# A change to a kernel

A Trainium2 kernel in raw Bass for eight cores. Each change is traced through the code before it is run; then its result is given, and at the end why.

## The inputs

From the reference program:

~~~python
D_MODEL = 2048
BATCH = 4
SEQ = 2048
DEPTH = 1
DEC_BATCH = 128
DEC_SEQ = 1
N_META = 16
D_SSD = D_MODEL
SSD_HEADDIM = 64
SSD_HEADS = D_SSD // SSD_HEADDIM
SSD_GROUPS = 4
SSD_STATE = 128
SSD_CONV = 4
D_SC = D_MODEL
SC_CONV = 3
CHUNK = 128
EPS = 1e-5
D_GN = SSD_GROUPS * SSD_STATE
D_XBC = D_SSD + 2 * D_GN
D_MIX = D_SSD + D_SC
SPLITS = (D_SSD, D_SSD + D_XBC, D_SSD + D_XBC + SSD_HEADS,
          D_SSD + D_XBC + SSD_HEADS + D_SC, D_SSD + D_XBC + SSD_HEADS + 2 * D_SC,
          D_SSD + D_XBC + SSD_HEADS + 3 * D_SC)
D_IN_PROJ = D_SSD + D_XBC + SSD_HEADS + 4 * D_SC
def setup_inputs(seed: int = 0) -> dict:
    key = jax.random.key(seed)
    ks = jax.random.split(key, 20)
    f32 = jnp.float32
    x_prompt = jax.random.normal(ks[0], (BATCH, SEQ, D_MODEL), f32)
    x_sample = jax.random.normal(ks[1], (DEC_BATCH, DEC_SEQ, D_MODEL), f32)
    state_ssm = 0.1 * jax.random.normal(ks[2], (DEPTH, DEC_BATCH, SSD_HEADS, SSD_HEADDIM, SSD_STATE), f32)
    state_ssd_conv = jax.random.normal(ks[3], (DEPTH, DEC_BATCH, SSD_CONV - 1, D_XBC), f32)
    state_short_conv = jax.random.normal(ks[4], (DEPTH, DEC_BATCH, SC_CONV - 1, D_SC), f32)
    meta_tokens = jax.random.normal(ks[5], (N_META, D_MODEL), f32)
    norm_w = 1.0 + 0.02 * jax.random.normal(ks[6], (DEPTH, D_MODEL), f32)
    w_in = jax.random.normal(ks[7], (DEPTH, D_MODEL, D_IN_PROJ), f32) * D_MODEL ** -0.5
    conv_ssd_w = jax.random.normal(ks[8], (DEPTH, SSD_CONV, D_XBC), f32) * SSD_CONV ** -0.5
    conv_ssd_b = 0.02 * jax.random.normal(ks[9], (DEPTH, D_XBC), f32)
    dt0 = jnp.exp(jax.random.uniform(ks[10], (DEPTH, SSD_HEADS), f32) * (math.log(0.1) - math.log(0.001)) + math.log(0.001))
    dt_bias = dt0 + jnp.log(-jnp.expm1(-dt0))
    a_log = jnp.log(jax.random.uniform(ks[11], (DEPTH, SSD_HEADS), f32, 1.0, 16.0))
    d_skip = 1.0 + 0.1 * jax.random.normal(ks[12], (DEPTH, SSD_HEADS), f32)
    ssd_norm_w = 1.0 + 0.02 * jax.random.normal(ks[13], (DEPTH, D_SSD), f32)
    conv_sc_w = jax.random.normal(ks[14], (DEPTH, SC_CONV, D_SC), f32) * SC_CONV ** -0.5
    sc_norm_w = 1.0 + 0.02 * jax.random.normal(ks[15], (DEPTH, D_SC), f32)
    w_out = jax.random.normal(ks[16], (DEPTH, D_MIX, D_MODEL), f32) * D_MIX ** -0.5
    final_norm_w = 1.0 + 0.02 * jax.random.normal(ks[17], (D_MODEL,), f32)
    return {"x_prompt": x_prompt, "x_sample": x_sample, "state_ssm": state_ssm,
            "state_ssd_conv": state_ssd_conv, "state_short_conv": state_short_conv,
            "meta_tokens": meta_tokens, "norm_w": norm_w, "w_in": w_in, "conv_ssd_w": conv_ssd_w,
            "conv_ssd_b": conv_ssd_b, "dt_bias": dt_bias, "a_log": a_log, "d_skip": d_skip,
            "ssd_norm_w": ssd_norm_w, "conv_sc_w": conv_sc_w, "sc_norm_w": sc_norm_w,
            "w_out": w_out, "final_norm_w": final_norm_w}
~~~

## The kernel

This version passes the check below. Parts that the changes do not touch are left out, as marked.

~~~python
import numpy as np
from contextlib import ExitStack
import concourse.bass as bass
import concourse.mybir as mybir
from concourse.bass_utils import run_bass_kernel_spmd
F32 = mybir.dt.float32
BF16 = mybir.dt.bfloat16
AF = mybir.ActivationFunctionType
ALU = mybir.AluOpType
AX = mybir.AxisListType
D = 2048
NE = 1056
HALO0, OWN0 = 16, 32
# ... lines 14 to 17 left out
HALVES = [(32, 544), (544, 1056)]
# ... lines 19 to 23 left out
        self.value, self.after = 0, {}
# ... lines 25 to 27 left out
        self.after[key] = self.value
# ... lines 29 to 32 left out
        self.after[key] = self.value
        return self.handle, 16
    def at(self, *key):
        return self.handle, (self.known[self.name][key] if self.known else 1)
# ... lines 37 to 52 left out
        for (c0, c1) in spans:
# ... lines 54 to 60 left out
def build(known=None):
# ... lines 62 to 88 left out
    JOBS, BLOCKS, OF_JOB, BANK_BEFORE, SLOT, SLOT_BEFORE = jobs_and_blocks()
    JP, JX, JZ, JS = 0, 20, 44, 60
# ... lines 91 to 93 left out
    with ExitStack() as es:
        E = es.enter_context
        def sig(name):
            s = Sig(E(nc.semaphore(name)), name, known)
            sigs[name] = s
            return s
        def sb(name, shape, dt):
            return E(nc.sbuf_tensor("s_" + name, shape, dt))
# ... lines 102 to 107 left out
        d_scr, d_copy, d_fin = sig("d_scr"), sig("d_copy"), sig("d_fin")
        d_rows = [sig("d_rows%d" % b) for b in range(2)]
        d_wout = [sig("d_wout%d" % b) for b in range(2)]
        d_res = [sig("d_res%d" % b) for b in range(9)]
        d_y = sig("d_y")
        bar = sig("bar")
# ... lines 114 to 119 stand in the diff
        pe_buf, act_buf, dve_buf = sig("pe_buf"), sig("act_buf"), sig("dve_buf")
        pe_rows, act_rows = sig("pe_rows"), sig("act_rows")
        pe_ssd, act_ssd, dve_ssd, pool_ssd = sig("pe_ssd"), sig("act_ssd"), sig("dve_ssd"), sig("pool_ssd")
        pe_smp, act_smp, dve_smp = sig("pe_smp"), sig("act_smp"), sig("dve_smp")
        pe_sum, act_sq = sig("pe_sum"), sig("act_sq")
# ... lines 125 to 136 left out
        post_t = sb("post", [128, 24, NE], BF16)
        post = [post_t[:, ct, :] for ct in range(24)]
# ... lines 139 to 142 left out
        gi = sb("gi", [128, 16896], BF16)
        gbc = gi[:, 0:4096].bitcast(F32)
        hnb = [gi[:, 12288 + 2048 * b:14336 + 2048 * b] for b in range(2)]
# ... lines 146 to 156 stand in the diff
        Sb = sb("Sb", [128, 2048], BF16)
        hnTP = post_t[:, 8:24, :]
        St = [post_t[:, 16 + 4 * k:20 + 4 * k, :].rearrange("p a b -> p (a b)").bitcast(F32)[:, 0:2048]
              .rearrange("p (j n) -> p j n", j=16) for k in range(2)]
        cm = sb("cm", [128, 512], F32)
# ... lines 162 to 171 stand in the diff
        dtb_bc, alog_bc = hvec[:, 0:32], hvec[:, 32:64]
        a_bc = sb("a_bc", [128, 32], F32)
        wdt = sb("wdt", [128, 16, 32], BF16)
        dtP = sb("dtP", [128, 8, 32], F32)
        dtaP = sb("dtaP", [128, 8, 32], F32)
        dtO, dtaO = dtP, dtaP
# ... lines 178 to 185 stand in the diff
        svraw = sb("svraw", [128, 16, 16, 3], F32)
        svacc = sb("svacc", [128, 48], F32)
        tsb = sb("tsb", [128, 16, 16], F32)
        xlastP = sb("xlastP", [128, 24, 3], F32)
# ... lines 190 to 196 stand in the diff
        rs16 = sb("rs16", [128, 2, 16], F32)
        smp_f = sb("smp_f", [128, 2048], F32)
        xin = [gi[:, 4096 + 4096 * b:8192 + 4096 * b].bitcast(F32) for b in range(2)] + [Sf, smp_f]
        BtokP = smp_f[:].bitcast(BF16).rearrange("p (c n) -> p c n", c=8)
        xddP = [post[4 + b][:, 0:1024] for b in range(2)]
        sxp = smp_f[:, 0:384].rearrange("p (a b) -> p a b", a=24)
        decx, dtx, xdts, ysT = [smp_f[:, 384 + 256 * i:640 + 256 * i].rearrange("p (a b) -> p a b", a=16) for i in range(4)]
# ... lines 204 to 215 left out
        def bank(i):
# ... lines 217 to 226 stand in the diff
            return cvec[:, 96 + ct:97 + ct]
# ... lines 228 to 299 left out
        def dt_pe(e, batch):
            src, tok0 = (hnTP, 0) if batch == "P" else (hnT, OWN0)
# ... lines 302 to 312 left out
        def dt_dve_sum(e, batch):
            e.wait_ge(*pe_dt.at(batch))
            e.wait_ge(*dve_init.at("a"))
            for n, (R, dt, dta, sums) in enumerate(dt_places(batch)):
                w = sums.shape[1]
                e.tensor_tensor(out=dt[0:R], in0=sums, in1=dtb_bc[0:R, :].unsqueeze(1).to_broadcast([R, w, 32]), op=ALU.add).then_inc(*dve_dt("sum", batch, n))
        def dt_act(e, batch):
            places = dt_places(batch)
            for n, (R, dt, dta, sums) in enumerate(places):
                e.wait_ge(*dve_dt.at("sum", batch, n))
                e.activation(out=dt[0:R], in_=dt[0:R], func=AF.Exp).then_inc(*act_dt("exp", batch, n))
            for n, (R, dt, dta, sums) in enumerate(places):
                e.wait_ge(*act_dt.at("exp", batch, n))
                e.activation(out=dt[0:R], in_=dt[0:R], func=AF.Ln, bias=1.0).then_inc(*act_dt("ln", batch, n))
        def dt_dve(e, batch):
            for n, (R, dt, dta, sums) in enumerate(dt_places(batch)):
                w = sums.shape[1]
                e.wait_ge(*act_dt.at("ln", batch, n))
                if batch == "P":
# ... lines 332 to 344 stand in the diff
                e.wait_ge(*pe_mm.at(OF_JOB[SLOT_BEFORE[j]][-1]))
            e.dma_start(out=Wp[:, 2048 * s:2048 * (s + 1)], in_=w_cols[col_tile(col)]).then_inc(*d_w[s].dma(j))
        def proj_steps_pe(e, n):
            j, kind, c0, c1, bk = BLOCKS[n]
            s, src = SLOT[j], (hnTP if kind == "P" else hnT)
# ... lines 350 to 378 left out
        def conv_evict_act(e, j, n):
            _, kind, c0, c1, bk = BLOCKS[n]
            rb, ct = j % 2, JOBS[j][1]
# ... lines 382 to 387 left out
        def conv_tap_act(e, j):
            ct, rb = JOBS[j][1], j % 2
# ... lines 390 to 460 left out
        def btok_act(e, j):
            e.wait_ge(*pe_pre.at("turned", j))
            e.copy(out=BtokP[:, :, 128 * j:128 * (j + 1)], in_=turned).then_inc(*act_pre("btok", j))
# ... lines 464 to 481 left out
        def first_act(e, j):
            ct = JOBS[j][1]
            e.wait_ge(*pe_pre.at("state", j))
            e.copy(out=Sf[:, 128 * ct:128 * (ct + 1)], in_=bank(5)[:, 0:128]).then_inc(*act_pre("first", j))
            if j == JX - 1:
                e.wait_ge(*act_pre.at("first", j))
                e.copy(out=Sb[:], in_=Sf[:]).then_inc(*act_pre("sb"))
        BUFS = [("x", scv[:, i, 1536 * h:1536 * (h + 1)], 12, i, h) for i in range(3) for h in range(2)]
        BUFS += [("v", ssc[:, i, :], 16, i, 0) for i in range(2)]
        def buffers_sp(e, r):
            kind, src, n, i, h = BUFS[r]
# ... lines 493 to 496 left out
            e.dma_start(out=xin[r % 2][0:16, 0:128 * n], in_=src).then_inc(*d_xin[r % 2].dma("buf", r))
# ... lines 498 to 500 left out
        def buffers_pe(e, r):
            kind, src, n, i, h = BUFS[r]
            pv = bank(7)[:, 0:16 * n].rearrange("p (j t) -> p j t", j=n)
            e.wait_ge(*d_xin[r % 2].at("buf", r))
            if r >= 1:
                e.wait_ge(*act_buf.at(r - 1))
            else:
                e.wait_ge(*dve_dt.at("sum", "O", 2))
            for j in range(n):
                ins = e.transpose(out=pv[:, j, :], in_=xin[r % 2][0:16, 128 * j:128 * (j + 1)], identity=identf[0:16, 0:16])
            ins.then_inc(*pe_buf(r))
        def buffers_act(e, r):
            kind, src, n, i, h = BUFS[r]
            pv = bank(7)[:, 0:16 * n].rearrange("p (j t) -> p j t", j=n)
            e.wait_ge(*pe_buf.at(r))
            if kind == "x":
                e.copy(out=sraw[:, 12 * h:12 * (h + 1), :, i], in_=pv).then_inc(*act_buf(r))
            else:
# ... lines 519 to 661 stand in the diff
            if i < 7:
                e.wait_ge(*dve_ssd.at("add", i, 3))
                e.copy(out=Sb[:], in_=Sf[:]).then_inc(*act_ssd("sb", i))
            yield
        def ssd_mt_dve(e, i, g):
            c0 = chunk(i)[0]
            ab = g % 2
# ... lines 669 to 729 stand in the diff
            for q in range(4):
                if q >= 2:
                    e.wait_ge(*act_ssd.at("fin", q - 2))
                for j in range(4 * q, 4 * q + 4):
                    ins = e.transpose(out=bank(5 + q % 2)[:, 128 * (j % 4):128 * (j % 4 + 1)], in_=Sf[:, 128 * j:128 * (j + 1)], identity=identf)
                ins.then_inc(*pe_ssd("fin", q))
        def fin_act(e):
            for q in range(4):
                e.wait_ge(*pe_ssd.at("fin", q))
                e.copy(out=stgf[:, 512 * q:512 * (q + 1)], in_=bank(5 + q % 2)).then_inc(*act_ssd("fin", q))
# ... lines 740 to 779 stand in the diff
            k = b % 2
# ... lines 781 to 786 left out
            e.dma_start(out=Bc[k], in_=scr[b:b + 1, :].to_broadcast([128, 1024])).then_inc(*d_bc[k].dma(b))
        def bctok_sp(e):
            e.wait_ge(*act_smp.at("bc", 1))
            e.dma_start(out=scr, in_=bctok[0:16, :]).then_inc(*d_scr.dma())
            e.wait_ge(*d_scr.at())
        def smp_sp(e):
            e.wait_ge(*dve_ssd.at("add", 7, 3))
# ... lines 794 to 822 left out
        def z_copy_act(e, n):
            j, kind, c0, c1, bk = BLOCKS[n]
# ... lines 825 to 838 left out
        def zn_act(e, k):
            if 0 <= k < 32:
                half, i = k // 16, k % 16
                c0, c1 = HALVES[half]
# ... lines 843 to 849 left out
        def zn_pe(e, k):
            if 0 <= k < 32:
                half, i = k // 16, k % 16
# ... lines 853 to 856 left out
        def zn_dve(e, k):
            if k in (15, 31):
                half = k // 16
                c0, c1 = 512 * half, 512 * (half + 1)
                e.wait_ge(*pe_zn.at(k))
                e.tensor_scalar(out=rstz[:, c0:c1], in0=bank(7), scalar1=1.0 / D, scalar2=EPS, op0=ALU.mult, op1=ALU.add).then_inc(*dve_zn("mean", half))
# ... lines 863 to 865 left out
            elif 38 <= k < 54:
                i = k - 38
                e.wait_ge(*dve_zn.at("rstd"))
                e.scalar_tensor_tensor(out=post[i][:, OWN0:NE], in0=post[i][:, OWN0:NE], scalar=cvec[:, 120 + i:121 + i],
                                       in1=rstz, op0=ALU.mult, op1=ALU.mult).then_inc(*dve_zn("tile", i))
        def sc_square_act(e, f):
            for half, (c0, c1) in enumerate(HALVES):
# ... lines 873 to 885 stand in the diff
                e.activation(out=acc[1][:, c0:c1], in_=acc[1][:, c0:c1], func=AF.Sqrt).then_inc(*act_norm("root", half))
        def sc_norm_dve(e):
            e.wait_ge(*dve_gate.at("sc", OF_JOB[JS + 63][2]))
            for half, (c0, c1) in enumerate(HALVES):
                e.wait_ge(*pe_sum.at(15, half))
                e.tensor_scalar(out=acc[1][:, c0:c1], in0=bank(5 + half), scalar1=1.0 / D, scalar2=EPS, op0=ALU.mult, op1=ALU.add).then_inc(*dve_norm("mean", half))
            for half, (c0, c1) in enumerate(HALVES):
                e.wait_ge(*act_norm.at("root", half))
                e.reciprocal(out=acc[1][:, c0:c1], in_=acc[1][:, c0:c1]).then_inc(*dve_norm("rstd", half))
        def sc_norm_tile_dve(e, f):
            if f == 0:
                e.wait_ge(*dve_norm.at("rstd", 1))
            e.scalar_tensor_tensor(out=ysc[f][:, OWN0:NE], in0=ysc[f][:, OWN0:NE], scalar=cvec[:, 184 + f:185 + f],
                                   in1=acc[1][:, OWN0:NE], op0=ALU.mult, op1=ALU.mult).then_inc(*dve_norm("tile", f))
        def c_act(e, j, n):
            _, kind, c0, c1, bk = BLOCKS[n]
# ... lines 902 to 909 left out
        def h_dve(e, j, n):
            _, kind, c0, c1, bk = BLOCKS[n]
# ... lines 912 to 1113 left out
            e.tensor_tensor(out=oa, in0=oa, in1=bank(n % 6)[0:R, 0:width], op=ALU.add).then_inc(*dve_out("sum", p, ti))
# ... lines 1115 to 1147 left out
        def tensor_program(e):
# ... lines 1149 to 1160 left out
            for j in range(2, JZ):
# ... lines 1162 to 1165 left out
                if j <= JX + 1:
                    turn_pe(e, j - 2)
                if 7 <= j <= JX + 2:
                    state_pe(e, j - 3)
                if 2 <= j <= 18 and j % 2 == 0:
# ... lines 1171 to 1181 stand in the diff
                        next(gate, None)
            fin_pe(e)
            for j in range(JS, JS + 64):
                for b, n in enumerate(OF_JOB[j]):
# ... lines 1186 to 1195 left out
        def scalar_program(e):
            e.wait_ge(*d_cm.at())
            e.copy(out=identb[:], in_=identf).then_inc(*act_init("consts"))
            for t in range(8):
                hn_act(e, t)
                if t:
                    hn_act_out(e, t - 1)
# ... lines 1203 to 1212 stand in the diff
                        dt_act(e, "P")
                    conv_evict_act(e, j, OF_JOB[j][1])
# ... lines 1215 to 1217 left out
                conv_tap_act(e, j)
                if j == 3:
# ... lines 1220 to 1246 stand in the diff
                    z_silu_act(e, 2 * i + 1)
# ... lines 1248 to 1276 left out
        def vector_program(e):
# ... lines 1278 to 1289 left out
            for j in range(JP, JZ):
# ... lines 1291 to 1296 left out
                if j == 26:
# ... lines 1298 to 1303 stand in the diff
            sconv_dve(e)
# ... lines 1305 to 1401 left out
    triL = np.triu(np.ones((128, 128), np.float32))
    triU = np.tril(np.ones((128, 128), np.float32), -1)
# ... lines 1404 to 1438 left out
        b, half = c // 2, c % 2
# ... lines 1440 to 1465 left out
        b, half = c // 2, c % 2
# ... lines 1467 to 1478 left out
~~~

## The check

Each version is built for the chip and then run in the instruction-level simulator with its race detector on. The run must end, and the outputs must be finite and agree with the reference within bounds. A version can fail by a data race, a semaphore race, a deadlock, NaN or inf, wrong values, a read of memory that it has not written, or a refusal by the build. The simulator fills memory that was never written with NaN and refuses most reads of bytes that still belong to an earlier tile.

## Change 1, to the kernel above

~~~diff
--- before.py
+++ after.py
@@ -114,6 +114,7 @@
         act_init, dve_init = sig("act_init"), sig("dve_init")
         act_hn, dve_hn, pe_tr = sig("act_hn"), sig("dve_hn"), sig("pe_tr")
         act_dt, dve_dt, pe_dt = sig("act_dt"), sig("dve_dt"), sig("pe_dt")
+        pe_sums, act_sums, dve_sums = sig("pe_sums"), sig("act_sums"), sig("dve_sums")
         pe_mm, act_ev, dve_ev = sig("pe_mm"), sig("act_ev"), sig("dve_ev")
         act_conv, dve_conv = sig("act_conv"), sig("dve_conv")
         pe_pre, act_pre, dve_pre = sig("pe_pre"), sig("act_pre"), sig("dve_pre")
@@ -146,11 +147,12 @@
         decT = [gi[:, 4160 + 1024 * b:5184 + 1024 * b].rearrange("p (r l) -> p r l", r=8) for b in range(2)]
         MT = [gi[:, 6208 + 1024 * b:7232 + 1024 * b].rearrange("p (r l) -> p r l", r=8) for b in range(2)]
         CTe = [gi[:, 512 * b:512 * (b + 1)].rearrange("p (r l) -> p r l", r=4) for b in range(4)]
-        CBm = gi[:, 9216:9728].rearrange("p (g l) -> p g l", g=4)
-        xdt = gi[:, 9728:11776]
-        xdd = gi[:, 11776:13824]
-        Btok = gi[:, 13824:14336]
-        zraw = [gi[:, 14336:16448].bitcast(F32), gi[:, 2048:4160].bitcast(F32)]
+        Eb = [gi[:, 8256 + 512 * b:8768 + 512 * b].rearrange("p (r l) -> p r l", r=4) for b in range(2)]
+        CBm = gi[:, 9280:9792].rearrange("p (g l) -> p g l", g=4)
+        xdt = gi[:, 9792:11840]
+        xdd = gi[:, 11840:13888]
+        Btok = gi[:, 13888:14400]
+        zraw = [gi[:, 14400:16512].bitcast(F32), gi[:, 2048:4160].bitcast(F32)]
         ysc_t = gi[:, 0:16896].rearrange("p (f t) -> p f t", f=16)
         ysc = [ysc_t[:, f, :] for f in range(16)]
         Sf = sb("Sf", [128, 2048], F32)
@@ -162,10 +164,9 @@
         identf, triL, triU, onesf = cm[:, 0:128], cm[:, 128:256], cm[:, 256:384], cm[:, 384:512]
         identb = sb("identb", [128, 128], BF16)
         onesb = sb("onesb", [128, 128], BF16)
-        triLb = sb("triLb", [128, 128], BF16)
-        dth_all = sb("dth_all", [128, 8, 2, 32], BF16)
-        penb = sb("penb", [128, 128], BF16)
-        negacs = sb("negacs", [128, 32], F32)
+        negacs = sb("negacs", [128, 8, 32], F32)
+        halo_f = sb("halo_f", [128, 2, 32], F32)
+        sel3 = sb("sel3", [96, 32], BF16)
         sq16 = sb("sq16", [128, 2, 16, 16], F32)
         cvec = sb("cvec", [128, 216], F32)
         hvec = sb("hvec", [128, 128], F32)
@@ -178,8 +179,6 @@
         dtH = sb("dtH", [16, 2, 32], F32)
         dtS = sb("dtS", [16, 2, 32], F32)
         sm = sb("sm", [128, 8, 32], F32)
-        eacs = sb("eacs", [128, 32], BF16)
-        eacsT = sb("eacsT", [32, 128], BF16)
         ss = sb("ss", [128, 8], F32)
         sxraw = sb("sxraw", [128, 24, 16], F32)
         sraw = gi[:, 12288:15360].bitcast(F32).rearrange("p (a b c) -> p a b c", a=24, b=16)
@@ -190,7 +189,10 @@
         xlastE = sb("xlastE", [128, 24, 3], F32)
         vlast = sb("vlast", [128, 16, 2], F32)
         szs = sb("szs", [128, 16, 16], F32)
-        sqb = [sb("sqb%d" % b, [128, 512], BF16) for b in range(2)]
+        sq_b = sb("sq_b", [128, 1024], BF16)
+        sqb = [sq_b[:, 512 * b:512 * (b + 1)] for b in range(2)]
+        acsT3 = sq_b[0:96, :].rearrange("p (c l) -> p c l", c=8)
+        cd_all = tsb[:].rearrange("p a b -> p (a b)").rearrange("p (c h) -> p c h", c=8)
         dAT = sb("dAT", [32, 2, 16], F32)
         ysn = sb("ysn", [128, 32, 16], BF16)
         junk = sb("junk", [128, 128], F32)
@@ -217,10 +219,8 @@
             return ps[:, 512 * i:512 * (i + 1)]
         def bank_bf(i):
             return ps[:, 512 * i:512 * (i + 1)].bitcast(BF16)
-        b1bf = bank_bf(1)
         xtok_ps = ps[:, 1024:2048].bitcast(BF16).rearrange("p (c t) -> p c t", c=16)
-        btok_ps = bank_bf(0)[:, 0:512].rearrange("p (g t) -> p g t", g=4)
-        sm_ps = bank(1)[:, 128:224]
+        btok_ps = bank_bf(1)[:, 0:512].rearrange("p (g t) -> p g t", g=4)
         def cw(i, ct):
             return cvec[:, 24 * i + ct:24 * i + ct + 1]
         def cb_(ct):
@@ -332,13 +332,51 @@
                     e.tensor_scalar(out=dt[0:R], in0=dt[0:R], scalar1=hvec[:, 64:65], scalar2=None, op0=ALU.mult).then_inc(*dve_dt("mask"))
                     e.wait_ge(*dve_dt.at("mask"))
                 e.tensor_tensor(out=dta[0:R], in0=dt[0:R], in1=a_bc[0:R, :].unsqueeze(1).to_broadcast([R, w, 32]), op=ALU.mult).then_inc(*dve_dt("dta", batch, n))
-            if batch == "O":
-                e.wait_ge(*dve_dt.at("dta", "O", 0))
-                e.tensor_copy(out=dth_all[:, :, 0, :], in_=dtaO[:]).then_inc(*dve_dt("high"))
-                e.wait_ge(*dve_dt.at("high"))
-                e.tensor_copy(out=sm[:], in_=dth_all[:, :, 0, :]).then_inc(*dve_dt("high32"))
-                e.wait_ge(*dve_dt.at("high32"))
-                e.tensor_tensor(out=dth_all[:, :, 1, :], in0=dtaO[:], in1=sm[:], op=ALU.subtract).then_inc(*dve_dt("low"))
+        acs3 = gi[:, 4096:4864].rearrange("p (c r) -> p c r", c=8)
+        acr = gi[:, 5120:5632].bitcast(F32).rearrange("p (c h) -> p c h", c=8)
+        sums7 = bank(7)[:, 0:256].rearrange("p (c h) -> p c h", c=8)
+        def sums_pe(e, part):
+            flat = dtaO[:].rearrange("p c h -> p (c h)")
+            if part == 0:
+                e.wait_ge(*dve_dt.at("dta", "O", 2))
+                e.matmul(bank(7)[:, 0:256], lhsT=triU, rhs=flat, start=True, stop=True)
+                e.matmul(bank(7)[:, 256:512], lhsT=onesf, rhs=flat, start=True, stop=True).then_inc(*pe_sums(part))
+            elif part == 1:
+                e.wait_ge(*act_sums.at("total"))
+                e.matmul(bank(7)[:, 0:256], lhsT=triL, rhs=flat, start=True, stop=True)
+                e.matmul(bank(7)[0:16, 256:288], lhsT=triU[0:16, 0:16], rhs=dtH[:, 1, :], start=True, stop=True)
+                e.matmul(bank(7)[:, 288:320], lhsT=onesf[0:16, :], rhs=dtH[:, 1, :], start=True, stop=True).then_inc(*pe_sums(part))
+            else:
+                e.wait_ge(*dve_sums.at("low"))
+                e.wait_ge(*act_sums.at("htotal"))
+                for c in range(8):
+                    ins = e.transpose(out=bank_bf(7)[0:96, 128 * c:128 * (c + 1)], in_=acs3[:, c, :], identity=identb[:])
+                ins.then_inc(*pe_sums(part))
+        def sums_act(e, part):
+            e.wait_ge(*pe_sums.at(part))
+            if part == 0:
+                e.activation(out=sm[:], in_=sums7, func=AF.Exp).then_inc(*act_sums("end"))
+                e.activation(out=cd_all, in_=bank(7)[:, 256:512].rearrange("p (c h) -> p c h", c=8), func=AF.Exp).then_inc(*act_sums("total"))
+            elif part == 1:
+                e.activation(out=negacs[:], in_=sums7, func=AF.Copy, scale=-1.0).then_inc(*act_sums("negacs"))
+                e.activation(out=halo_f[0:16, 0, :], in_=bank(7)[0:16, 256:288], func=AF.Exp).then_inc(*act_sums("hend"))
+                e.activation(out=halo_f[:, 1, :], in_=bank(7)[:, 288:320], func=AF.Exp).then_inc(*act_sums("htotal"))
+            else:
+                e.copy(out=acsT3, in_=bank_bf(7)[0:96, :].rearrange("p (c l) -> p c l", c=8)).then_inc(*act_sums("acsT3"))
+        def sums_dve(e, part):
+            if part == 0:
+                e.wait_ge(*act_sums.at("end"))
+                e.tensor_tensor(out=sm[:], in0=sm[:], in1=dtO[:], op=ALU.mult).then_inc(*dve_sums("w2"))
+            else:
+                e.wait_ge(*act_sums.at("htotal"))
+                e.tensor_tensor(out=halo_f[0:16, 0, :], in0=halo_f[0:16, 0, :], in1=dtH[:, 0, :], op=ALU.mult).then_inc(*dve_sums("hw2"))
+                e.tensor_scalar(out=acr, in0=negacs[:], scalar1=-1.0, scalar2=None, op0=ALU.mult).then_inc(*dve_sums("acs"))
+                for k, name in enumerate(("high", "mid", "low")):
+                    e.wait_ge(*dve_sums.at("acs" if k == 0 else "rest%d" % k))
+                    e.tensor_copy(out=acs3[:, :, 32 * k:32 * k + 32], in_=acr).then_inc(*dve_sums(name))
+                    if k < 2:
+                        e.wait_ge(*dve_sums.at(name))
+                        e.tensor_tensor(out=acr, in0=acr, in1=acs3[:, :, 32 * k:32 * k + 32], op=ALU.subtract).then_inc(*dve_sums("rest%d" % (k + 1)))
         def w_pool(e, j):
             s, col = SLOT[j], JOBS[j][2]
             if SLOT_BEFORE[j] is not None:
@@ -519,143 +557,111 @@
                 e.copy(out=svraw[:, :, :, i], in_=pv).then_inc(*act_buf(r))
         def chunk(i):
             if i < 0:
-                return HALO0, 16, dtH[:, 0, :], dtH[:, 1, :]
-            return OWN0 + 128 * i, 128, dtO[:, i, :], dtaO[:, i, :]
-        def quarter(g, hh):
-            qq = 2 * g + hh
-            return qq % 4, (0 if qq % 2 == 0 else 2), (1 if qq % 2 == 0 else 3)
+                return HALO0, 16, dtH[:, 0, :], halo_f[0:16, 0, :], halo_f[:, 1, :]
+            return OWN0 + 128 * i, 128, dtO[:, i, :], sm[:, i, :], cd_all[:, i, :]
+        STATE_BANK = (0, 1, 4, 5)
         def ssd_seg_pe(e, i, g):
-            dth = dth_all[:, i, :, :]
-            for r in range(8):
-                h = 8 * g + r
-                outp = bank(4 + r // 4)[:, 128 * (r % 4):128 * (r % 4 + 1)]
-                if r % 4 == 0:
-                    if g == 0 and i >= 0:
-                        e.wait_ge(*dve_ssd.at("add", i - 1, 3))
-                    if g >= 1:
-                        e.wait_ge(*act_ssd.at("dec", i, g - 1, r // 4))
-                for hl in range(2):
-                    e.matmul(outp, lhsT=dth[:, hl, h:h + 1].to_broadcast([128, 128]), rhs=triLb[:], start=(hl == 0), stop=False)
-                ins = e.matmul(outp, lhsT=identb[:], rhs=penb[:], start=False, stop=True)
-                if r % 4 == 3:
-                    ins.then_inc(*pe_ssd("seg", i, g, r // 4))
-        def ssd_cte_pe(e, i, g):
-            for hh in range(2):
-                cbi, eb, yb = quarter(g, hh)
-                if (g, hh) == (0, 0):
-                    e.wait_ge(*act_ssd.at("btok", i))
-                if (g, hh) == (0, 1):
-                    e.wait_ge(*dve_ssd.at("xdt", i))
-                if g >= 1:
-                    e.wait_ge(*dve_ssd.at("cte", i, g - 1, hh))
-                for r4 in range(4):
-                    h = 8 * g + 4 * hh + r4
-                    ins = e.matmul(bank(eb)[:, 128 * r4:128 * (r4 + 1)], lhsT=identb[0:32, h:h + 1].to_broadcast([32, 128]),
-                                   rhs=eacsT[:], start=True, stop=True)
-                ins.then_inc(*pe_ssd("e", i, g, hh))
+            for half in range(2):
+                if g == 0 and i == 0:
+                    e.wait_ge(*act_sums.at("acsT3"))
+                if g == 0:
+                    e.wait_ge(*dve_ssd.at("add", i - 1, 2 + half))
+                else:
+                    e.wait_ge(*act_ssd.at("dec", i, g - 1, half))
+                for r in range(4):
+                    h = 8 * g + 4 * half + r
+                    ins = e.matmul(bank(4 + half)[:, 128 * r:128 * (r + 1)], lhsT=sel3[:, h:h + 1].to_broadcast([96, 128]),
+                                   rhs=acsT3[:, i, :], start=True, stop=True)
+                ins.then_inc(*pe_ssd("seg", i, g, half))
         def ssd_y_pe(e, i, g):
             ab = g % 2
             e.wait_ge(*dve_ssd.at("mt", i, g))
             for hh in range(2):
-                cbi, eb, yb = quarter(g, hh)
+                q = 2 * g + hh
                 e.wait_ge(*dve_ssd.at("cte", i, g, hh))
                 if g >= 1:
                     e.wait_ge(*dve_ssd.at("y", i, g - 1, hh))
+                elif hh == 0:
+                    e.wait_ge(*dve_ssd.at("cbm", i))
+                else:
+                    e.wait_ge(*act_ssd.at("btok", i))
                 for t2 in range(2):
                     tt = 2 * hh + t2
-                    yps = bank(yb)[:, 128 * t2:128 * (t2 + 1)]
+                    yps = bank(hh)[:, 128 * t2:128 * (t2 + 1)]
                     for hp in range(2):
                         r = 2 * tt + hp
                         h = 8 * g + r
                         e.matmul(yps[64 * hp:64 * hp + 64, :], lhsT=xdt[:, 64 * h:64 * h + 64], rhs=MT[ab][:, r, :], start=True, stop=False)
-                        ins = e.matmul(yps[64 * hp:64 * hp + 64, :], lhsT=Sb[:, 64 * h:64 * h + 64], rhs=CTe[cbi][:, r - 4 * hh, :], start=False, stop=True)
+                        ins = e.matmul(yps[64 * hp:64 * hp + 64, :], lhsT=Sb[:, 64 * h:64 * h + 64], rhs=CTe[q % 4][:, r - 4 * hh, :], start=False, stop=True)
                 ins.then_inc(*pe_ssd("y", i, g, hh))
+        def ssd_xtok_pe(e, i):
+            c0, L = chunk(i)[0:2]
+            if i >= 0:
+                e.wait_ge(*dve_ssd.at("xdd" if i == 0 else "xdt", i - 1))
+            for ct in range(16):
+                ins = e.transpose(out=xtok_ps[0:L, ct, :], in_=post[ct][:, c0:c0 + L], identity=identb[:])
+            ins.then_inc(*pe_ssd("xtok", i))
         def ssd_pe(e, i):
-            c0, L, dt_ap, dta_ap = chunk(i)
+            c0, L = chunk(i)[0:2]
             with_y = i >= 0
-            if i >= 0:
-                e.wait_ge(*dve_ssd.at("add", i - 1, 3))
-                e.wait_ge(*act_ssd.at("btok", i - 1))
-            e.matmul(sm_ps[0:L, 0:32], lhsT=triU[0:L, 0:L], rhs=dta_ap, start=True, stop=True)
-            ins = e.matmul(sm_ps[:, 32:64], lhsT=onesf[0:L, :], rhs=dta_ap, start=True, stop=True)
-            if with_y:
-                ins = e.matmul(sm_ps[0:L, 64:96], lhsT=triL[0:L, 0:L], rhs=dta_ap, start=True, stop=True)
-            ins.then_inc(*pe_ssd("sums", i))
-            if with_y:
+            if i < 0:
+                ssd_xtok_pe(e, i)
+            else:
+                e.wait_ge(*dve_ssd.at("add", i - 1, 0))
                 for g in range(4):
                     ins = e.matmul(bank(0)[:, 128 * g:128 * (g + 1)], lhsT=post[16 + g][:, c0:c0 + 128],
                                    rhs=post[20 + g][:, c0:c0 + 128], start=True, stop=True)
                 ins.then_inc(*pe_ssd("cb", i))
-            for ct in range(16):
-                ins = e.transpose(out=xtok_ps[0:L, ct, :], in_=post[ct][:, c0:c0 + L], identity=identb[:])
-            ins.then_inc(*pe_ssd("xtok", i))
-            yield 4
-            if with_y:
-                e.wait_ge(*act_ssd.at("negacs", i))
-                e.transpose(out=b1bf[0:32, 0:128], in_=eacs[:], identity=identb[:]).then_inc(*pe_ssd("eacst", i))
-                e.wait_ge(*dve_ssd.at("cbm", i))
+                e.wait_ge(*dve_ssd.at("add", i - 1, 1))
             for g in range(4):
                 ins = e.transpose(out=btok_ps[0:L, g, :], in_=post[16 + g][:, c0:c0 + L], identity=identb[:])
             ins.then_inc(*pe_ssd("btok", i))
-            yield 0
+            yield 4
             if with_y:
                 ssd_seg_pe(e, i, 0)
                 ssd_seg_pe(e, i, 1)
                 yield 4
-                e.wait_ge(*act_ssd.at("eacst", i))
-                ssd_cte_pe(e, i, 0)
+                ssd_y_pe(e, i, 0)
                 ssd_seg_pe(e, i, 2)
                 yield 4
-                ssd_cte_pe(e, i, 1)
-                ssd_y_pe(e, i, 0)
-                yield 4
+                ssd_y_pe(e, i, 1)
                 ssd_seg_pe(e, i, 3)
-                ssd_cte_pe(e, i, 2)
-                yield 0
-                ssd_y_pe(e, i, 1)
-                ssd_cte_pe(e, i, 3)
                 yield 4
                 ssd_y_pe(e, i, 2)
                 ssd_y_pe(e, i, 3)
-                yield 0
-                e.wait_ge(*dve_ssd.at("y", i, 3, 1))
+                yield 4
             e.wait_ge(*act_ssd.at("btok", i))
+            if i < 7:
+                ssd_xtok_pe(e, i + 1)
             e.wait_ge(*dve_ssd.at("xdd", i))
             for g in range(4):
-                e.matmul(bank(2 + g), lhsT=Btok[0:L, 128 * g:128 * (g + 1)], rhs=xdd[0:L, 512 * g:512 * (g + 1)],
+                if with_y and g < 2:
+                    e.wait_ge(*dve_ssd.at("y", i, 3, g))
+                if with_y and g >= 2:
+                    e.wait_ge(*act_ssd.at("dec", i, 3, g - 2))
+                e.matmul(bank(STATE_BANK[g]), lhsT=Btok[0:L, 128 * g:128 * (g + 1)], rhs=xdd[0:L, 512 * g:512 * (g + 1)],
                          start=True, stop=True).then_inc(*pe_ssd("state", i, g))
             yield 4
         def ssd_dec_act(e, i, g):
             ab = g % 2
-            for r in range(8):
-                h = 8 * g + r
-                if r % 4 == 0:
-                    e.wait_ge(*pe_ssd.at("seg", i, g, r // 4))
-                    if r == 0 and g >= 2:
-                        e.wait_ge(*dve_ssd.at("mt", i, g - 2))
-                ins = e.activation(out=decT[ab][:, r, :], in_=bank(4 + r // 4)[:, 128 * (r % 4):128 * (r % 4 + 1)],
-                                   func=AF.Exp, bias=negacs[:, h:h + 1])
-                if r % 4 == 3:
-                    ins.then_inc(*act_ssd("dec", i, g, r // 4))
+            for half in range(2):
+                e.wait_ge(*pe_ssd.at("seg", i, g, half))
+                if g >= 1:
+                    e.wait_ge(*dve_ssd.at("cte", i, g - 1, half))
+                e.activation(out=Eb[half], in_=bank(4 + half).rearrange("p (r l) -> p r l", r=4), func=AF.Exp).then_inc(*act_ssd("e", i, g, half))
+                if g >= 2 and half == 0:
+                    e.wait_ge(*dve_ssd.at("mt", i, g - 2))
+                for r in range(4):
+                    h = 8 * g + 4 * half + r
+                    ins = e.activation(out=decT[ab][:, 4 * half + r, :], in_=bank(4 + half)[:, 128 * r:128 * (r + 1)],
+                                       func=AF.Exp, bias=negacs[:, i, h:h + 1])
+                ins.then_inc(*act_ssd("dec", i, g, half))
         def ssd_act(e, i):
-            c0, L, dt_ap, dta_ap = chunk(i)
-            with_y = i >= 0
-            dend, cd = sm[0:L, 1, :], sm[:, 2, :]
-            e.wait_ge(*pe_ssd.at("sums", i))
-            if i >= 0:
-                e.wait_ge(*dve_ssd.at("w2", i - 1))
-                e.wait_ge(*pool_ssd.at(i - 1))
-            e.activation(out=dend, in_=sm_ps[0:L, 0:32], func=AF.Exp).then_inc(*act_ssd("dend", i))
-            e.activation(out=cd, in_=sm_ps[:, 32:64], func=AF.Exp).then_inc(*act_ssd("cd", i))
-            if with_y:
-                e.activation(out=eacs[:], in_=sm_ps[:, 64:96], func=AF.Exp).then_inc(*act_ssd("eacs", i))
-                e.activation(out=negacs[:], in_=sm_ps[:, 64:96], func=AF.Copy, scale=-1.0).then_inc(*act_ssd("negacs", i))
-                e.wait_ge(*pe_ssd.at("eacst", i))
-                e.copy(out=eacsT[:], in_=b1bf[0:32, 0:128]).then_inc(*act_ssd("eacst", i))
+            L = chunk(i)[1]
             e.wait_ge(*pe_ssd.at("btok", i))
             e.copy(out=Btok[0:L, :], in_=btok_ps[0:L].rearrange("p g t -> p (g t)")).then_inc(*act_ssd("btok", i))
-            if with_y:
-                e.wait_ge(*act_ssd.at("negacs", i))
+            yield
+            if i >= 0:
                 for g in range(4):
                     ssd_dec_act(e, i, g)
                     yield
@@ -669,61 +675,64 @@
             e.wait_ge(*act_ssd.at("dec", i, g, 1))
             if g >= 2:
                 e.wait_ge(*pe_ssd.at("y", i, g - 2, 1))
-            e.tensor_tensor(out=MT[ab], in0=decT[ab], in1=CBm[:, g, :].unsqueeze(1).to_broadcast([128, 8, 128]), op=ALU.mult).then_inc(*dve_ssd("mt", i, g))
+            e.scalar_tensor_tensor(out=MT[ab], in0=decT[ab], scalar=1.0, in1=CBm[:, g, :].unsqueeze(1).to_broadcast([128, 8, 128]),
+                                   op0=ALU.min, op1=ALU.mult).then_inc(*dve_ssd("mt", i, g))
+        def ssd_cte_dve(e, i, g):
+            c0 = chunk(i)[0]
             for hh in range(2):
-                cbi, eb, yb = quarter(g, hh)
-                e.wait_ge(*pe_ssd.at("e", i, g, hh))
-                e.tensor_tensor(out=CTe[cbi], in0=bank(eb).rearrange("p (r l) -> p r l", r=4),
-                                in1=post[20 + g][:, c0:c0 + 128].unsqueeze(1).to_broadcast([128, 4, 128]), op=ALU.mult).then_inc(*dve_ssd("cte", i, g, hh))
+                e.wait_ge(*act_ssd.at("e", i, g, hh))
+                if g >= 2:
+                    e.wait_ge(*pe_ssd.at("y", i, g - 2, hh))
+                e.tensor_tensor(out=CTe[(2 * g + hh) % 4], in0=Eb[hh], in1=post[20 + g][:, c0:c0 + 128].unsqueeze(1).to_broadcast([128, 4, 128]),
+                                op=ALU.mult).then_inc(*dve_ssd("cte", i, g, hh))
         def ssd_y_dve(e, i, g):
             c0 = chunk(i)[0]
             for hh in range(2):
-                cbi, eb, yb = quarter(g, hh)
                 e.wait_ge(*pe_ssd.at("y", i, g, hh))
                 for t2 in range(2):
                     ct = 4 * g + 2 * hh + t2
-                    yps = bank(yb)[:, 128 * t2:128 * (t2 + 1)]
+                    yps = bank(hh)[:, 128 * t2:128 * (t2 + 1)]
                     ins = e.scalar_tensor_tensor(out=post[ct][:, c0:c0 + 128], in0=post[ct][:, c0:c0 + 128], scalar=cvec[:, 200 + ct:201 + ct],
                                                  in1=yps, op0=ALU.mult, op1=ALU.add)
                 ins.then_inc(*dve_ssd("y", i, g, hh))
         def ssd_dve(e, i):
-            c0, L, dt_ap, dta_ap = chunk(i)
+            c0, L, dt_ap, w2 = chunk(i)[0:4]
             with_y = i >= 0
-            dend, w2 = sm[0:L, 1, :], sm[0:L, 3, :]
             xt3 = xtok_ps[0:L].rearrange("p c t -> p (c t)").rearrange("p (h q) -> p h q", h=32)
+            e.wait_ge(*pe_ssd.at("xtok", i))
+            e.tensor_tensor(out=xdd[0:L, :].rearrange("p (h q) -> p h q", h=32), in0=xt3,
+                            in1=w2.unsqueeze(2).to_broadcast([L, 32, 64]), op=ALU.mult).then_inc(*dve_ssd("xdd", i))
             if with_y:
                 e.wait_ge(*pe_ssd.at("cb", i))
                 e.tensor_tensor(out=CBm, in0=bank(0).rearrange("p (g l) -> p g l", g=4),
                                 in1=triL.unsqueeze(1).to_broadcast([128, 4, 128]), op=ALU.mult).then_inc(*dve_ssd("cbm", i))
-            e.wait_ge(*act_ssd.at("dend", i))
-            e.tensor_tensor(out=w2, in0=dt_ap, in1=dend, op=ALU.mult).then_inc(*dve_ssd("w2", i))
-            e.wait_ge(*pe_ssd.at("xtok", i))
-            e.wait_ge(*dve_ssd.at("w2", i))
-            e.tensor_tensor(out=xdd[0:L, :].rearrange("p (h q) -> p h q", h=32), in0=xt3,
-                            in1=w2.unsqueeze(2).to_broadcast([L, 32, 64]), op=ALU.mult).then_inc(*dve_ssd("xdd", i))
-            if with_y:
                 e.tensor_tensor(out=xdt[0:L, :].rearrange("p (h q) -> p h q", h=32), in0=xt3,
                                 in1=dt_ap.unsqueeze(2).to_broadcast([L, 32, 64]), op=ALU.mult).then_inc(*dve_ssd("xdt", i))
-                e.wait_ge(*act_ssd.at("eacst", i))
+                e.wait_ge(*dve_ssd.at("xdt", i))
+                ssd_cte_dve(e, i, 0)
                 ssd_mt_dve(e, i, 0)
+                ssd_cte_dve(e, i, 1)
                 ssd_mt_dve(e, i, 1)
                 ssd_y_dve(e, i, 0)
+                ssd_cte_dve(e, i, 2)
                 ssd_mt_dve(e, i, 2)
                 ssd_y_dve(e, i, 1)
+                ssd_cte_dve(e, i, 3)
                 ssd_mt_dve(e, i, 3)
                 ssd_y_dve(e, i, 2)
                 ssd_y_dve(e, i, 3)
-            sb0 = 2
             e.wait_ge(*pool_ssd.at(i))
             for g in range(4):
                 e.wait_ge(*pe_ssd.at("state", i, g))
-                e.tensor_tensor(out=Sf[:, 512 * g:512 * (g + 1)], in0=Sf[:, 512 * g:512 * (g + 1)], in1=bank(sb0 + g), op=ALU.add).then_inc(*dve_ssd("add", i, g))
+                e.tensor_tensor(out=Sf[:, 512 * g:512 * (g + 1)], in0=Sf[:, 512 * g:512 * (g + 1)], in1=bank(STATE_BANK[g]), op=ALU.add).then_inc(*dve_ssd("add", i, g))
         def ssd_pool(e, i):
-            e.wait_ge(*act_ssd.at("cd", i))
             if i >= 0:
                 e.wait_ge(*act_ssd.at("sb", i - 1))
+            else:
+                e.wait_ge(*act_pre.at("sb"))
+                e.wait_ge(*act_sums.at("htotal"))
             e.tensor_tensor(out=Sf[:].rearrange("p (h q) -> p h q", h=32), in0=Sf[:].rearrange("p (h q) -> p h q", h=32),
-                            in1=sm[:, 2, :].unsqueeze(2).to_broadcast([128, 32, 64]), op=ALU.mult).then_inc(*pool_ssd(i))
+                            in1=chunk(i)[4].unsqueeze(2).to_broadcast([128, 32, 64]), op=ALU.mult).then_inc(*pool_ssd(i))
         def fin_pe(e):
             e.wait_ge(*dve_ssd.at("add", 7, 3))
             e.wait_ge(*act_ev.at(OF_JOB[JS][0] - 1))
@@ -740,40 +749,44 @@
         def fin_sp(e):
             e.wait_ge(*act_ssd.at("fin", 3))
             e.dma_start(out=ssm_fin.rearrange("(j p) n -> p j n", p=128), in_=stgf.rearrange("p (j n) -> p j n", j=16)).then_inc(*d_fin.dma())
-        def smp_prep_pe(e):
-            e.wait_ge(*act_smp.at("da"))
-            for q in range(2):
-                src = dtS[:, 1, :] if q == 0 else dtS[:, 0, :]
-                ins = e.transpose(out=bank(4)[0:32, 16 * q:16 * (q + 1)], in_=src, identity=identf[0:16, 0:16])
-            ins.then_inc(*pe_smp("dat"))
+        def spread_pe(e, part):
+            if part == 0:
+                e.wait_ge(*act_smp.at("da"))
+                e.wait_ge(*act_buf.at(len(BUFS) - 1))
+                for q in range(2):
+                    ins = e.transpose(out=bank(7)[0:32, 16 * q:16 * (q + 1)], in_=dtS[:, 1 - q, :], identity=identf[0:16, 0:16])
+                ins.then_inc(*pe_smp("dat"))
+                return
             e.wait_ge(*act_smp.at("dat"))
             for q in range(2):
-                pv = bank(4 + q)[:, 0:256].rearrange("p (j b) -> p j b", j=16)
+                pv = bank(7)[:, 256 * q:256 * q + 256].rearrange("p (j b) -> p j b", j=16)
                 for j in range(16):
                     for hp in range(2):
                         h = 2 * j + hp
                         ins = e.matmul(pv[64 * hp:64 * hp + 64, j, :], lhsT=identf[0:32, h:h + 1].to_broadcast([32, 64]),
                                        rhs=dAT[:, q, :], start=True, stop=True)
-                ins.then_inc(*pe_smp("spread", q))
+            ins.then_inc(*pe_smp("spread"))
+        def spread_act(e, part):
+            if part == 0:
+                e.wait_ge(*pe_smp.at("dat"))
+                e.copy(out=dAT[:].rearrange("h q b -> h (q b)"), in_=bank(7)[0:32, 0:32]).then_inc(*act_smp("dat"))
+                return
+            e.wait_ge(*pe_smp.at("spread"))
+            for q in range(2):
+                e.copy(out=(decx if q == 0 else dtx), in_=bank(7)[:, 256 * q:256 * q + 256].rearrange("p (j b) -> p j b", j=16)).then_inc(*act_smp("spread", q))
+        def bc_pe(e):
             for q in range(8):
-                if q % 4 == 0:
-                    e.wait_ge(*act_smp.at("spread", q // 4))
                 ins = e.transpose(out=bank(4 + q // 4)[0:16, 128 * (q % 4):128 * (q % 4 + 1)], in_=sxp[:, 16 + q, :], identity=identf)
                 if q % 4 == 3:
                     ins.then_inc(*pe_smp("bc", q // 4))
             e.wait_ge(*act_smp.at("bc", 1))
-        def smp_prep_act(e):
-            e.activation(out=dtS[:, 1, :], in_=dtS[:, 1, :], func=AF.Exp).then_inc(*act_smp("da"))
-            e.wait_ge(*pe_smp.at("dat"))
-            e.copy(out=dAT[:].rearrange("h q b -> h (q b)"), in_=bank(4)[0:32, 0:32]).then_inc(*act_smp("dat"))
-            for q in range(2):
-                e.wait_ge(*pe_smp.at("spread", q))
-                e.copy(out=(decx if q == 0 else dtx), in_=bank(4 + q)[:, 0:256].rearrange("p (j b) -> p j b", j=16)).then_inc(*act_smp("spread", q))
+        def bc_act(e):
             for q in range(2):
                 e.wait_ge(*pe_smp.at("bc", q))
                 e.copy(out=bctok[0:16, 512 * q:512 * (q + 1)], in_=bank(4 + q)[0:16, :]).then_inc(*act_smp("bc", q))
         def smp_prep_dve(e):
             e.wait_ge(*act_smp.at("spread", 1))
+            e.wait_ge(*act_conv.at("ssilu"))
             e.tensor_tensor(out=xdts, in0=sxp[:, 0:16, :], in1=dtx, op=ALU.mult).then_inc(*dve_smp("xdt"))
             e.memset(ysT.rearrange("p a b -> p (a b)"), 0.0).then_inc(*dve_smp("clear"))
         def smp_load_sp(e, b):
@@ -873,13 +886,13 @@
                 e.wait_ge(*dve_gate.at("sc", OF_JOB[JS + 4 * f + 3][2]))
                 if f >= 1:
                     e.wait_ge(*pe_sum.at(f - 1, half))
-                e.activation(out=sqb[half][:], in_=ysc[f][:, c0:c1], func=AF.Square).then_inc(*act_sq(f, half))
+                e.activation(out=sqb[half], in_=ysc[f][:, c0:c1], func=AF.Square).then_inc(*act_sq(f, half))
         def sc_sum_pe(e, f):
             for half in range(2):
                 e.wait_ge(*act_sq.at(f, half))
                 if f == 0:
                     e.wait_ge(*act_ssd.at("fin", 3))
-                e.matmul(bank(5 + half), lhsT=onesb[:], rhs=sqb[half][:], start=(f == 0), stop=(f == 15)).then_inc(*pe_sum(f, half))
+                e.matmul(bank(5 + half), lhsT=onesb[:], rhs=sqb[half], start=(f == 0), stop=(f == 15)).then_inc(*pe_sum(f, half))
         def sc_norm_act(e):
             for half, (c0, c1) in enumerate(HALVES):
                 e.wait_ge(*dve_norm.at("mean", half))
@@ -1171,11 +1184,15 @@
                     hn_pe(e, 8 + (j - 2) // 2)
                 if j == 25:
                     dt_pe(e, "O")
-                if 29 <= j < 37:
-                    buffers_pe(e, j - 29)
+                if j in (28, 30, 32):
+                    sums_pe(e, (j - 28) // 2)
+                if 33 <= j < 41:
+                    buffers_pe(e, j - 33)
+                if j >= 41 and j < 43:
+                    spread_pe(e, j - 41)
             barrier(e, 0, "pe")
             gate = z_steps_pe(e)
-            smp_prep_pe(e)
+            bc_pe(e)
             for i in range(-1, 8):
                 for room in ssd_pe(e, i):
                     for _ in range(room if i >= 0 else 0):
@@ -1203,10 +1220,20 @@
             hn_act_out(e, 7)
             e.wait_ge(*d_const.at(1))
             e.copy(out=onesb[:], in_=onesf)
-            e.copy(out=triLb[:], in_=triL)
-            e.activation(out=penb[:], in_=triU, func=AF.Copy, scale=-30000.0)
+            for k in range(3):
+                e.copy(out=sel3[32 * k:32 * k + 32, :], in_=identf[32 * k:32 * k + 32, 32 * k:32 * k + 32])
             e.activation(out=a_bc[:], in_=alog_bc, func=AF.Exp).then_inc(*act_init("a"))
             for j in range(JP, JZ):
+                if 3 <= j <= 6:
+                    btok_act(e, j - 3)
+                if 8 <= j <= JX + 3:
+                    first_act(e, j - 4)
+                if j in (29, 31, 33):
+                    sums_act(e, (j - 29) // 2)
+                if 34 <= j < 42:
+                    buffers_act(e, j - 34)
+                if 42 <= j < 44:
+                    spread_act(e, j - 42)
                 if j < 2:
                     conv_evict_act(e, j, OF_JOB[j][0])
                     if j == 0:
@@ -1220,27 +1247,24 @@
                     decay_act(e)
                 if j >= 1:
                     conv_silu_act(e, j - 1)
-                if 3 <= j <= 6:
-                    btok_act(e, j - 3)
-                if 8 <= j <= JX + 3:
-                    first_act(e, j - 4)
                 if 1 <= j <= 17 and j % 2:
                     hn_act(e, 8 + (j - 1) // 2)
                 if 3 <= j <= 19 and j % 2:
                     hn_act_out(e, 8 + (j - 3) // 2)
                 if j == 26:
                     dt_act(e, "O")
-                if 30 <= j < 38:
-                    buffers_act(e, j - 30)
+                if j == 29:
+                    e.wait_ge(*dve_dt.at("dta", "O", 1))
+                    e.activation(out=dtS[:, 1, :], in_=dtS[:, 1, :], func=AF.Exp).then_inc(*act_smp("da"))
             conv_silu_act(e, JZ - 1)
             sconv_act(e)
             barrier(e, 0, "act")
-            smp_prep_act(e)
+            bc_act(e)
             gate = iter(range(OF_JOB[JZ][0], OF_JOB[JS][0]))
             for i in range(-1, 8):
                 for part, _ in enumerate(ssd_act(e, i)):
                     if i >= 0:
-                        for _ in range((0, 1, 1, 3, 1)[part]):
+                        for _ in range((1, 0, 1, 1, 2, 1)[part]):
                             z_copy_act(e, next(gate))
                 if i >= 0:
                     z_silu_act(e, 2 * i)
@@ -1298,6 +1322,10 @@
                     dt_dve_sum(e, "O")
                 if j == 27:
                     dt_dve(e, "O")
+                if j == 30:
+                    sums_dve(e, 0)
+                if j == 31:
+                    sums_dve(e, 1)
                 conv_dve(e, j)
                 if 1 <= j <= 17 and j % 2:
                     hn_dve(e, 8 + (j - 1) // 2)
~~~

### Trace

1. Diff in order.
- Signals: `pe_sums`, `act_sums`, `dve_sums` added.
- `gi`: `Eb` at 8256:9280; `CBm`, `xdt`, `xdd`, `Btok` and `zraw[0]` shift by 64, ending at 16512.
- Consts: `triLb`, `penb`, `dth_all`, `eacs`, `eacsT` removed; `negacs` grows; `halo_f`, `sel3` added.
- Overlays: `acsT3` on `sq_b`, `cd_all` on `tsb`. `btok_ps` moves to bank 1.
- New `sums_pe/act/dve`: bank 7, `acs3` = gi 4096:4864, `acr` = gi 5120:5632.
- SSD: segments in banks 4 and 5, y in banks 0 and 1, state in (0,1,4,5), `xtok` one chunk early in banks 2 and 3; exponent of C from `Eb`; `min` in MT.
- Sample spreading moves before the barrier onto bank 7; `bc_*` stays after it.
- Schedules: sums on PE at j=28, 30, 32, on ACT at 29, 31, 33, on DVE at 30, 31; buffers four jobs later; z copies re-dealt.

2. Space and shapes. `gi` ends at 16512 of 16896. Negacs grows by 896 bytes, while `dth_all`, `triLb`, `penb`, `eacs` and `eacsT` release more than that, so growth is small. `acs3` is 8 x 96 = 768 columns; its transposes are [96,128] bf16, eight of them filling 1024 bf16 = 2 KiB of bank 7. `sel3` copies start at partitions 0, 32, 64, from diagonal blocks of the identity. All are legal.

3. Bank 7 chain. PE j=28 waits `dve_dt.at("dta","O",2)`, which DVE posts at j=27. ACT j=29 reads both halves and posts `end`, `total`. PE j=30 waits `total` before overwriting. ACT j=31 reads and posts `htotal`. DVE j=31 waits `htotal`, then posts `low`. PE j=32 waits `low` and `htotal`. ACT j=33 copies `acsT3`. Each wait points to an earlier job, so no cycle appears. The two `start=True` matmuls in one bank clear bits, but neither group accumulates later; the Trainium skill's PSUM page says bits, not data, are cleared.

4. After that, does `buffers_pe(0)` at j=33 overwrite bank 7 before ACT reads `acsT3`? Its shown wait is `dve_dt.at("sum", "O", 2)`, which is met back at j=26. PE at j=33 writes `bank(7)[:, 0:192]` by transposes. ACT reads `bank_bf(7)[0:96,:]` only after `pe_sums(2)`, in its j=33 trip. No wait on `act_sums.at("acsT3")` stands in `buffers_pe`; that wait is first made in `ssd_seg_pe`, after the barrier. Between the two, PE at j=33 runs projection matmuls, whose block waits are left out; those bind banks to older evictions, and nothing printed ties them to ACT's j=33 copy. ACT runs `sums_act(2)` at the top of j=33, before its own j=33 evictions; a PE wait for an eviction of ACT job 33 would be needed to order it. PE entering `buffers_pe(0)` has issued at most job 33 or so, and with bank reuse over several banks it waits only for evictions of earlier blocks. So PE's write of bank 7 and ACT's read of it are unordered. The PSUM page counts a TensorE write against a ScalarE read on one bank and quadrant as a collision.

5. Is the same gap closed at the earlier parts? Part 1 waits `total`, and part 2 waits `htotal`; only the hand-over from part 2 to `buffers_pe(0)` lacks an ACT wait. `buffers_pe(1)` waits `act_buf(0)`, which follows `acsT3` on ACT, so only r=0 is open. `spread_pe(0)` waits `act_buf(7)`; that one is closed.

6. gi 4096 is also `xin[0]`. `buffers_sp(0)` writes `xin[0][0:16, 0:1536]` as fp32, so gi 4096:7168 on partitions 0 to 15. DVE at j=31 writes `acs3` and `acr` inside that range, and PE reads r=0 only at j=33. What orders the DMA after PE's j=32 transposes? `buffers_sp` is unchanged, and its wait lines are left out; being unchanged, they cannot name the three new signals. The printed DVE and PE lines of `sums_*` wait on no `d_xin`. If the DMA follows the last use of the slot by the norm tiles (done by about j=19), DVE overwrites the loaded buffer, and the two are unordered. The deciding lines are unseen, so this is a second suspicion, not the ground.

7. Overflow. `decT` is exp(acs_l - acs_s) without the former -30000 mask, so above the diagonal it can reach inf. `op0=ALU.min` with 1.0 then caps it before `CBm`, whose `triL` product holds zero there: 1 x 0 = 0. It is finite after MT; whether the check looks at `decT` itself is not shown.

8. SSD reuse. `ssd_pe(i)` writes bank 0 after `add(i-1,0)` and bank 1 after `add(i-1,1)`. y on bank 0 waits `cbm`, y on bank 1 waits ACT `btok`. State on banks 0 and 1 waits `y(i,3,g)`, on banks 4 and 5 `dec(i,3,g-2)`. `xtok(i+1)` waits `xdt(i)`. Eb[half] is rewritten after `cte(g-1, half)`; at g=0 the segment's wait on `add(i-1, 2 + half)` follows all of DVE's `cte(i-1)`. CTe at g>=2 waits y(g-2). `Sb` for y is covered since `mt` follows `dec(i)`, which follows `sb(i-1)` on ACT's FIFO. DVE writes `xdd(i+1)` only after its own `add(i,3)`, so after the state matmuls. These close.

9. Z room and samples. ACT has six parts with (1,0,1,1,2,1) = 6 copies, as many as before; PE still yields 24 steps per chunk. `decx` and `dtx` lie in smp_f 384:896, clear of `sxp` at 0:384; `BtokP` readers end with job 19's state, awaited by `first_act`. `dtS` exp waits `dta` of place 1; that place's contents are left out. `tsb`'s other users are left out too.

10. Weighing. The first weakness in program order is at jobs 31 to 33: `acs3` and `acr` over the incoming `xin[0]`, then `buffers_pe(0)` over bank 7 with no wait on `acsT3`. The second is the better grounded, because its whole wait list is printed, save for a possible indirect order through projection evictions. Both are accesses that nothing printed orders. The inf in `decT` and the `tsb` overlay rank below. The forecast is a data race.

Verdict before the run: it fails with a data race (chance of passing: 20 in 100).

### Result

The version failed with a data race.

~~~text
RaceCondition: Single-core race (core 0)
WRITE(s_gi) without proper synchronization with prior op WRITE(s_gi) that updates d_xin0 to 144, but this WRITE only waited on d_xin0 >= 128. The prior op is SDMA packets on HWDGE queue of SP (qSPDynamicHW) engines 0,1,2,3,4,5,6,7,8,9,10,11,12,13,14,15 (#22 on engine 0).
Prior Instruction I-16131 :  SP DMACopy out=[dt.float32@s_gi_set+2048:[[8448, 16], [1, 1536]]] in=[dt.float32@scv_set:[[9216, 16], [1, 1536]]] queue=qSPDynamicHW mode=Copy oob_is_err=True cce_op=AluOpType.bypass single_packet=False ant_dge_precooked=True  update:S[d_xin0]+=16
Current Instruction I-13056 : DVE TensorScalarPtr out=[dt.float32@s_gi_set+2560:[[8448, 128], [1, 256]]] in=[dt.float32@s_negacs_set:[[256, 128], [1, 256]], -1] op0=AluOpType.mult reverse0=False op1=AluOpType.bypass reverse1=False apply_transpose=False is_tensor_scalar_addr=False is_scalar_tensor_tensor=False is_tensor_tensor_scan=False negate_second_output=False  update:S[dve_sums]++1
~~~

## Trying a fix

Step 6 found this: SP's I-16131 is `buffers_sp(0)`, raising `d_xin0` to 144; DVE's I-13056 writes `acr` having waited only for 128. The load must follow `pe_sums` part 2, the last reader of `acs3`. Step 4's bank 7 hand-over needs `acsT3` likewise.

~~~diff
--- before.py
+++ after.py
@@ -533,4 +533,6 @@
             else:
                 e.wait_ge(*dve_hn.at("scaled", 16 - r))
+            if r == 0:
+                e.wait_ge(*pe_sums.at(2))
             e.dma_start(out=xin[r % 2][0:16, 0:128 * n], in_=src).then_inc(*d_xin[r % 2].dma("buf", r))
         def copies_sp(e):
@@ -544,5 +546,5 @@
                 e.wait_ge(*act_buf.at(r - 1))
             else:
-                e.wait_ge(*dve_dt.at("sum", "O", 2))
+                e.wait_ge(*act_sums.at("acsT3"))
             for j in range(n):
                 ins = e.transpose(out=pv[:, j, :], in_=xin[r % 2][0:16, 128 * j:128 * (j + 1)], identity=identf[0:16, 0:16])
~~~

PE's part 2 waits for `low`, so the load follows every use of `acs3` and `acr`; `xin[1]` starts at 8192, clear of both. `buffers_pe(0)` now follows ACT's read of bank 7. A deadlock would need an SP load behind buffer 0 that job 32 needs, or an ACT trip 32 waiting for later PE work; both are unlikely. The larger risk is a hidden fault, such as another user of `tsb` under `cd_all`. Chance of passing: 77 in 100.

The patched version produced NaN or inf.

~~~text
NonfiniteError: dt.float32@ps_set+2304:[[4096, 128], [1, 128]]_acted has 787 nonfinite elements, 4.803466796875%
~~~

### A second try, on top of the first

The race is gone; the fault it hid now shows, as step 7 foresaw in part. Offset 2304 lies in bank 4, columns 256 to 384: the [128, 128] input for r = 2 in `ssd_dec_act`. It holds `acs_l`; the bias adds `-acs_s`. Above the diagonal, l < s, the difference of falling sums is positive, and `AF.Exp` overflows once it passes about 88. The change dropped `penb`, and `ALU.min` in `ssd_mt_dve` comes after the exponential, where the check has already refused the inf. A repair must cap the exponent beforehand and leave `Eb` its uncapped `acs_l`. `Relu` of `acs_s - acs_l`, in place in fp32 after `Eb` is read, then `Exp` with scale -1, does this. Restoring the mask matmul would spoil `Eb`. The buffer must then hold plain `acs`, so both sign flips go.

~~~diff
--- before.py
+++ after.py
@@ -359,5 +359,5 @@
                 e.activation(out=cd_all, in_=bank(7)[:, 256:512].rearrange("p (c h) -> p c h", c=8), func=AF.Exp).then_inc(*act_sums("total"))
             elif part == 1:
-                e.activation(out=negacs[:], in_=sums7, func=AF.Copy, scale=-1.0).then_inc(*act_sums("negacs"))
+                e.activation(out=negacs[:], in_=sums7, func=AF.Copy, scale=1.0).then_inc(*act_sums("negacs"))
                 e.activation(out=halo_f[0:16, 0, :], in_=bank(7)[0:16, 256:288], func=AF.Exp).then_inc(*act_sums("hend"))
                 e.activation(out=halo_f[:, 1, :], in_=bank(7)[:, 288:320], func=AF.Exp).then_inc(*act_sums("htotal"))
@@ -371,5 +371,5 @@
                 e.wait_ge(*act_sums.at("htotal"))
                 e.tensor_tensor(out=halo_f[0:16, 0, :], in0=halo_f[0:16, 0, :], in1=dtH[:, 0, :], op=ALU.mult).then_inc(*dve_sums("hw2"))
-                e.tensor_scalar(out=acr, in0=negacs[:], scalar1=-1.0, scalar2=None, op0=ALU.mult).then_inc(*dve_sums("acs"))
+                e.tensor_scalar(out=acr, in0=negacs[:], scalar1=1.0, scalar2=None, op0=ALU.mult).then_inc(*dve_sums("acs"))
                 for k, name in enumerate(("high", "mid", "low")):
                     e.wait_ge(*dve_sums.at("acs" if k == 0 else "rest%d" % k))
@@ -652,11 +652,15 @@
                     e.wait_ge(*dve_ssd.at("cte", i, g - 1, half))
                 e.activation(out=Eb[half], in_=bank(4 + half).rearrange("p (r l) -> p r l", r=4), func=AF.Exp).then_inc(*act_ssd("e", i, g, half))
+                e.wait_ge(*act_ssd.at("e", i, g, half))
                 if g >= 2 and half == 0:
                     e.wait_ge(*dve_ssd.at("mt", i, g - 2))
                 for r in range(4):
                     h = 8 * g + 4 * half + r
-                    ins = e.activation(out=decT[ab][:, 4 * half + r, :], in_=bank(4 + half)[:, 128 * r:128 * (r + 1)],
-                                       func=AF.Exp, bias=negacs[:, i, h:h + 1])
-                ins.then_inc(*act_ssd("dec", i, g, half))
+                    seg = bank(4 + half)[:, 128 * r:128 * (r + 1)]
+                    ins = e.activation(out=seg, in_=seg, func=AF.Relu, bias=negacs[:, i, h:h + 1], scale=-1.0)
+                ins.then_inc(*act_ssd("gap", i, g, half))
+                e.wait_ge(*act_ssd.at("gap", i, g, half))
+                e.activation(out=decT[ab][:, 4 * half:4 * half + 4, :], in_=bank(4 + half).rearrange("p (r l) -> p r l", r=4),
+                             func=AF.Exp, scale=-1.0).then_inc(*act_ssd("dec", i, g, half))
         def ssd_act(e, i):
             L = chunk(i)[1]
~~~

Below and on the diagonal the result is `exp(acs_l - acs_s)` as before; above it `exp(0)` is 1, which `triL` removes. Every exponent is now at most zero. The new waits name earlier counts of the same engine, so they cannot close a cycle, and PE rewrites the bank only after `dec`. The remaining risks are the sign of both flips, another user of `tsb` under `cd_all`, and faults in chunks that no run has yet reached. Chance of passing: 80 in 100.

The patched version passed the check.

The run confirms the two waits and the capped exponent together; no run tested the bank 7 wait alone, and none was on a chip. The patch cures both faults. It gives up loading buffer 0 before PE's part 2, and each half now has four `Relu` steps and one `Exp` in place of four `Exp` steps into `decT`. That no SP load behind buffer 0 holds up job 32 rests on SP's left-out program; only the runs, which met no deadlock, bear it out. "The load must follow `pe_sums` part 2" holds only while the scratch stays inside `xin[0]`. `op0=ALU.min` could go, and `negacs` now holds plain `acs`.

## Why change 1 failed

The rule that decides the first fault comes from the message: of two overlapping writes, the earlier by a DMA on SP's queue and the later by DVE, the later one needs a wait that covers the earlier one's increment, or the earlier one has to be held until the later use is over. Here only the second keeps the data, since `buffers_pe(0)` reads the load after the scratch is written. The printed lines before the change keep no scratch in those columns in these jobs.

On a chip. The Trainium skill's DMA page says that only the full completion count shows that the data has landed. If the load lands first, DVE overwrites state columns before `buffers_pe(0)` transposes them; if it lands before job 32's transposes, running sums are lost on 16 partitions. The order on silicon was not run.

The second rule is the check's and comes from the second run: each activation output has to be finite by itself, so a later `ALU.min` does not excuse it. Before the change `penb` put -30000 above the diagonal ahead of the exponential.

The trace in hindsight. Step 10 put its weight on the wrong pair: it calls the bank 7 hand-over "the better grounded". The first run stopped at the `gi` overlap instead, which step 6 had found with the right ranges but left as a second suspicion.

Step 3 is false in "Each wait points to an earlier job": DVE's job 31 waits for `htotal`, which ACT posts in its own job 31, at the top of the trip. The no-cycle conclusion stands. Step 2's "so growth is small" is also off: with `halo_f` and `sel3` counted, the changed tensors shrink by 640 bytes per partition, 1856 released against 1216 added.

Step 6 rested on the unprinted waits of `buffers_sp`, steps 4 and 9 also on left-out lines. The first run settles step 6. Step 4's bank 7 race was not reported, and no run settles it, since the patched version adds the `acsT3` wait together with the other one. Step 7 saw the inf and left open whether the check looks at `decT`; the second run shows that it does, so step 10 ranked too low a fault that fails the version by itself. The patched version keeps `cd_all` on `tsb` and passes, so that overlay broke nothing the check sees.

To carry over. When new scratch is laid over a shared SBUF buffer, list every view and DMA destination overlapping its columns during those jobs, and look for one of two orders, by a direct wait or through other waits: the new writer comes after the DMA and every reader of what it loaded, or the DMA is issued after the last use of the scratch. When a mask ahead of an exponential is removed and the check wants every output finite, bound the exponent before it, not the result after it.
